# A change to a kernel

A Trainium2 kernel in raw Bass. Each change is traced through the code before it is run; then its result is given, and at the end why.

## The inputs

From the reference program:

~~~python
D_MODEL = 1024
BATCH = 1
SEQ = 256
DEPTH = 2
DEC_BATCH = 8
DEC_SEQ = 8
PAST_LEN = 2048
PAGE_SIZE = 128
N_PAIRS = DEPTH // 2
D_A = D_MODEL // 2
CONV_A = 31
D_INNER = D_MODEL
SSM_HEADDIM = 64
SSM_HEADS = D_INNER // SSM_HEADDIM
SSM_GROUPS = 2
SSM_STATE = 128
SSM_CONV = 4
CONV_DIM = D_INNER + 2 * SSM_GROUPS * SSM_STATE
SSD_CHUNK = 128
HEAD_DIM = 64
N_HEADS = (D_MODEL // 2) // HEAD_DIM
N_KV = 2
ROT_DIM = HEAD_DIM // 4
ROPE_THETA = 500000.0
IDX_HEADS = 4
IDX_DIM = 64
TOPK_MAX = 256
Q_BLOCK = 128
D_D = D_MODEL // 2
CONV_D = 3
D_FF = 2816
N_EXPERTS = 8
TOP_K = 2
EPS = 1e-6
NEG = -1e30
E_SPLIT = [D_A, D_A, D_INNER, CONV_DIM, SSM_HEADS]
O_SPLIT = [N_HEADS * HEAD_DIM, N_KV * HEAD_DIM, N_KV * HEAD_DIM, IDX_HEADS * IDX_DIM, IDX_DIM, IDX_HEADS, D_D, D_D, D_D]
E_IN = sum(E_SPLIT)
O_IN = sum(O_SPLIT)
E_MIX = D_A + D_INNER
O_MIX = N_HEADS * HEAD_DIM + D_D
kernel_name = 'hybrid_conformer_ssd_dsa_decoder_step'
F32 = jnp.float32
~~~

The reference program's inputs, by name, type and shape:

~~~text
x_prompt: float32 [1, 256, 1024]
x_sample: float32 [8, 8, 1024]
state_conv_a: float32 [1, 8, 30, 512]
state_ssm: float32 [1, 8, 16, 64, 128]
state_conv_b: float32 [1, 8, 3, 1536]
cache_k: float32 [1, 160, 128, 2, 64]
cache_v: float32 [1, 160, 128, 2, 64]
cache_kidx: float32 [1, 160, 128, 64]
state_conv_d: float32 [1, 8, 2, 512]
page_table: int32 [8, 16]
e_norm_mix: float32 [1, 1024]
e_w_in: float32 [1, 1024, 3600]
e_conv_a_w: float32 [1, 31, 512]
e_conv_a_b: float32 [1, 512]
e_ln_a_g: float32 [1, 512]
e_ln_a_b: float32 [1, 512]
e_conv_b_w: float32 [1, 4, 1536]
e_conv_b_b: float32 [1, 1536]
e_dt_bias: float32 [1, 16]
e_a_log: float32 [1, 16]
e_d_skip: float32 [1, 16]
e_ssm_norm: float32 [1, 1024]
e_w_out: float32 [1, 1536, 1024]
e_norm_ffn: float32 [1, 1024]
e_w_gate: float32 [1, 1024, 2816]
e_w_up: float32 [1, 1024, 2816]
e_w_down: float32 [1, 2816, 1024]
o_norm_mix: float32 [1, 1024]
o_w_in: float32 [1, 1024, 2628]
o_q_norm: float32 [1, 64]
o_k_norm: float32 [1, 64]
o_kidx_g: float32 [1, 64]
o_kidx_b: float32 [1, 64]
o_conv_d_w: float32 [1, 3, 512]
o_w_out: float32 [1, 1024, 1024]
o_norm_ffn: float32 [1, 1024]
o_w_router: float32 [1, 1024, 8]
o_b_router: float32 [1, 8]
o_we_gate: float32 [1, 8, 1024, 2816]
o_we_up: float32 [1, 8, 1024, 2816]
o_we_down: float32 [1, 8, 2816, 1024]
~~~

## The kernel

This version passes the check below. Parts that the changes do not touch are left out, as marked.

~~~python
from contextlib import ExitStack
import concourse.bass as bass
from concourse import mybir
from concourse.alu_op_type import AluOpType as ALU
F32 = mybir.dt.float32
F32R = mybir.dt.float32r
I32 = mybir.dt.int32
U32 = mybir.dt.uint32
ACT = mybir.ActivationFunctionType
AX = mybir.AxisListType.X
ds = bass.ds
P = 128
WORDS = 53184
KEPT = 34436
D = 1024
KD = D // P
SEQ = 256
NB = 8
NT = 8
NS = NB * NT
T = SEQ + NS
TILES = [(0, 0, P), (1, P, P), (2, 2 * P, NS)]
DA = 512
CA = DA // P
WA = 31
XC = 12
WB = 4
NH = 16
HP = 64
NG = 2
NST = 128
DFF = 2816
FS = 256
NSTEP = DFF // FS
NE = 8
PAST = 2048
PAGE = 128
N_POOL = 160
NPG = PAST // PAGE
KEYS = PAST + NT
TOPP = 64
TOPS = 256
EPS = 1e-6
NEG = -1e30
TAKEN = -3e38
CAP = 128
NBLOCK = -(-T // CAP)
NOVER = (2 * T - 1) // CAP
NQ = 8
HD = 64
E_IN = 2 * DA + D + XC * P + NH
O_IN = 512 + 128 + 128 + 256 + 64 + 4 + 3 * DA
CONST = {}
# ... lines 54 to 59 left out
NCONST = _at
# ... lines 61 to 63 left out
    def put(name, a):
        o, w = CONST[name]
        a = np.asarray(a, np.float32).reshape(a.shape[0], -1)
        c[:a.shape[0], o:o + a.shape[1]] = a
# ... lines 68 to 95 left out
RING = 0
SLOT = 4096
STEP = 8 * FS * 2 + 2 * D
NSLOT = 4
NSLOT0 = 3
TAIL = RING + 4 * SLOT
FIXED = RING + NSLOT * STEP
class Own:
    def __init__(self, eng, semaphore):
        self.eng, self.semaphore, self.n = eng, semaphore, 0
    def mark(self, ins):
        ins.then_inc(self.semaphore, 1)
        self.n += 1
    def wait(self, behind=0):
        if self.n > behind:
            self.eng.wait_ge(self.semaphore, self.n - behind)
    def link(self, ins):
        self.mark(ins)
        self.wait()
def step_program(nc, inp, out):
    with ExitStack() as ctx:
        arena = ctx.enter_context(nc.sbuf_tensor("arena", [P, KEPT], F32))
        with nc.sbuf_tensor("parts", [P, WORDS - KEPT], F32R) as parts:
            pass
        zone = ctx.enter_context(nc.sbuf_tensor("zone", [P, WORDS - KEPT], F32))
        psum = ctx.enter_context(nc.psum_tensor("psum", [P, 8 * 512], F32))
        sems = {}
        def sem(name):
            if name not in sems:
                sems[name] = ctx.enter_context(nc.semaphore(name))
            return sems[name]
        where = [FIXED]
        def at(off, *dims):
            n = 1
            for d in dims:
                n *= d
            if off >= KEPT:
                v = zone[:, off - KEPT:off - KEPT + n]
            else:
                assert off + n <= KEPT
                v = arena[:, off:off + n]
            if len(dims) == 2:
                v = v.rearrange("p (a b) -> p a b", a=dims[0])
            elif len(dims) == 3:
                v = v.rearrange("p (a b c) -> p a b c", a=dims[0], b=dims[1])
            elif len(dims) == 4:
                v = v.rearrange("p (a b c d) -> p a b c d", a=dims[0], b=dims[1], c=dims[2])
            return v
        def new(*dims):
            n = 1
            for d in dims:
                n *= d
            v = at(where[0], *dims)
            where[0] += n
            assert where[0] <= WORDS, where[0]
            return v
        def bank(i, *dims):
            v = psum[:, 512 * i:512 * i + 512]
            if dims:
                n = 1
                for d in dims:
                    n *= d
                v = psum[:, 512 * i:512 * i + n]
                if len(dims) == 2:
                    v = v.rearrange("p (a b) -> p a b", a=dims[0])
                elif len(dims) == 3:
                    v = v.rearrange("p (a b c) -> p a b c", a=dims[0], b=dims[1])
            return v
        const = new(NCONST)
        K = {n: const[:, o:o + w] for n, (o, w) in CONST.items()}
# ... lines 166 to 171 left out
        HEAD_ROW = FIXED + CONST["head_row"][0]
        x = new(3, D)
        HT = where[0]
        hT = new(KD, T)
# ... lines 176 to 187 left out
        FREE = where[0]
# ... lines 189 to 193 left out
        XBC = where[0]
        xbc_p = new(XC, WB - 1 + SEQ)
        xbc_s = new(XC, NB, WB - 1 + NT)
        Z = where[0]
        z = new(3, D)
        XT = where[0]
# ... lines 200 to 204 left out
        TMP = TAIL + XC * T + 3 * NG * NST
# ... lines 206 to 217 left out
        h_oldT = at(TAIL, D)
        p_state = at(TAIL, D)
        dA_rows = at(TAIL + D, D)
        c_pad = at(FREE + 4 * 286 + 4 * 8 * 38, NG, NB, NS)
        raw_dt = new(3, NH)
        dts, dA, dt_abs, dt_log = new(3, NH), new(3, NH), new(3, NH), new(3, NH)
        negcum, w_end, e_cum, e_last, neg_a, w_arg = [new(NH) for _ in range(6)]
        decs = new(KD, NB)
        w_dt = new(KD, NH)
        u_last = at(TMP + 2 * D, CA, NS)
        xbc_last = at(TMP + 2 * D + CA * NS, XC, NB * 3)
        tail_us, tail_up, tail_xp = at(XT, 512), at(XT + 512, 512), at(XT + 1024, XC * P)
        tail_xs = mixT[:, CA:CA + 5, :].rearrange("p a b -> p (a b)")[:, 0:XC * P]
        cumT = at(TMP + 3 * D, P)
        gs, gms, grs = new(2), new(2), new(2)
        silu_t = at(FREE, 2, T)
        ff = at(FREE + 2 * T, 4, T)
        def slot(s):
            o = RING + s * STEP
            return at(o, KD, FS), at(o + KD * FS, KD, FS), at(o + 2 * KD * FS, 2, D)
        where[0] = FREE
        qT = new(4, T)
        kkT = new(2, T)
        qiT = new(4, T)
        mix1T = new(KD, T)
        v_new = new(NB, P)
        q_blk = new(NB, 64)
        WORK = where[0]
        work_s = new(KEYS)
        bias_p = new(2, SEQ)
        rep = new(4, P)
        qi_b = new(NB, 32)
        ws = new(2, NS)
        best = new(8)
        mx, nmx, sums, rsum = new(8), new(8), new(8), new(8)
        qk_ss, qk_ms, qk_rs = new(30), new(30), new(30)
# ... lines 254 to 257 left out
        ZB = where[0]
# ... lines 259 to 273 left out
        KIDX = NPG * HD
# ... lines 275 to 278 left out
        K_AT = [RING + PAST * i for i in (0, 1, 4, 5, 8, 9)] + [HEAD_ROW, B3 + KEYS]
        V_AT = [RING + PAST * i for i in (2, 3, 6, 7, 10, 11)] + [B3 + KEYS + PAST, RING]
# ... lines 281 to 290 left out
        MH = FREE + 3 * NE * CAP + 6 * CAP
# ... lines 292 to 299 left out
        top_f = new(3, 8)
        counts, more, before = new(NE), [new(NE) for _ in range(NBLOCK - 1)], new(NE)
        upto = [new(16), new(16)]
        over_e, over_at, over_rank = new(NOVER + 1), new(NOVER), new(3, 1)
        over_i = new(NOVER + 1).bitcast(I32)
        gap, e_gap, g_one, g_two = new(3), new(3), new(3), new(3)
        pieces1 = [(5, 512, 512), (0, 1024, 68), (1, 0, 512), (2, 1092, 512), (3, 2116, 512), (4, 1604, 512)]
        PIECE1_AT = {5: 3 * SLOT, 0: 4 * SLOT, 1: 0, 2: SLOT, 3: 2 * SLOT, 4: 3 * SLOT}
        def piece1(p):
            return at(RING + PIECE1_AT[p], KD, 68 if p == 0 else 512)
        def out_piece(h):
            return at(RING + (2 + h) * SLOT, KD, 512)
        RSTD = [1, 5, 6, 9]
        ONCE = {
            "vector": ["dt_abs_ready", "dA_ready", "ua_centred", "var_ready", "ua_normed", "c_pad_ready", "dA_rows_ready",
                       "tok_cleared", "ki_centred", "din_free", "q_packed", "sc_p_taken", "work_s_ready",
                       "rep_ready", "cd_last_ready", "conv_d_ready", "q_blk_ready", "bias_s_ready", "routed_ready", "gap_ready", "over_ready"
                       ],
            "scalar": ["dt_log_ready", "neg_a_ready", "squares_ready", "std_ready", "decs_ready", "qk_squared", "ki_squared", "ws_ready",
                       "e_gap_ready"],
            "tensor": ["paramsT_mm", "dt_mm", "tails_mm", "mean_mm", "var_mm", "inter_mm", "dA_sum_mm", "stateT1_mm",
                       "wsT_mm", "isum_mm", "logits_mm", "rank_mm"],
        }
        done = {engine: 0 for engine in ONCE}
        def reached(name):
            for engine, names in ONCE.items():
                if name in names:
                    return sem(engine + "_reached"), names.index(name) + 1
        def reaches(name):
            for engine, names in ONCE.items():
                if name in names:
                    assert names[done[engine]] == name, name
                    done[engine] += 1
                    return sem(engine + "_reached"), 1
        def while_overflow(eng, body):
            eng.wait_ge(*reached("over_ready"))
            n = eng.value_load(over_i[0:1, NOVER:NOVER + 1], min_val=0, max_val=NOVER)
            with eng.Fori(0, NOVER) as w:
                with eng.If(w < n):
                    body(w)
# ... lines 340 to 346 left out
        def piece(n):
            return at(RING + (n % 4) * SLOT, 8, 512)
        @block.sync
        def _(sp):
            sp.dma_start(pages.bitcast(I32)[0:1, :], inp["page_table"].rearrange("b j -> (b j)").unsqueeze(0)
                         ).then_inc(sem("const_in"), 16)
            for i, (t, t0, n) in enumerate(TILES):
                src = inp["x_prompt"][0, t0:t0 + n, :] if t < 2 else inp["x_sample"].rearrange("b t d -> (b t) d")
                sp.dma_start(x[0:n, t, :], src).then_inc(sem("x_in"), 16)
            sp.dma_start(const, inp["constants"]).then_inc(sem("const_in"), 16)
            for n, (name, k0, nk, c0, nc_) in enumerate(pieces0):
# ... lines 358 to 365 left out
            def ff_step(names, e, j):
                s_ = j % (NSLOT0 if e is None else NSLOT)
                g, u, dn = slot(s_)
                for dst, name, rows_ in ((g, names[0], False), (u, names[1], False), (dn, names[2], True)):
# ... lines 370 to 374 left out
                    else:
                        src = (w[j * FS:(j + 1) * FS, :].rearrange("(k p) n -> p k n", p=P) if rows_ else
                               w[:, j * FS:(j + 1) * FS].rearrange("(k p) n -> p k n", p=P))
                    sp.dma_start(dst, src).then_inc(sem(f"weights{s_}"), 16)
            def load_pages(b, buffers, source):
                with sp.Fori(0, NPG // 4) as j4:
                    for u in range(4):
                        page = sp.value_load(pages.bitcast(I32)[0:1, ds(j4 * 4 + (u + b * NPG), 1)], min_val=0,
                                             max_val=N_POOL - 1)
                        for buffer, name in zip(buffers, source):
                            src = inp[name][0, ds(page, 1)]
                            src = src.rearrange("a p d -> p a d" if name == "cache_kidx" else "a p g d -> p a (g d)")
                            sp.dma_start(buffer[b][:, ds(j4 * 4 + u, 1), :], src).then_inc(sem(f"pages_in{b // 2}"), 16)
            sp.wait_ge(sem("const_in"), 32)
            for j in range(NSTEP):
                if j < NSLOT0:
                    sp.wait_ge(sem("mix_out_mm"), 5 if j == 0 else 8)
                else:
                    sp.wait_ge(sem("ff_used"), j - NSLOT0 + 1)
                ff_step(("e_w_gate", "e_w_up", "e_w_down"), None, j)
                if j >= NSTEP - NB:
                    load_pages(j - (NSTEP - NB), (kidx,), ("cache_kidx",))
            for (p, c0, nc_), (signal, last) in zip(pieces1, (("ff_used", 9), ("ff_used", 9), ("ff_used", 10), ("ff_used", 11),
                                                              ("ff_used", 11), ("tok_mm", 3))):
                sp.wait_ge(sem(signal), last)
                sp.dma_start(piece1(p)[:, :, 0:nc_], inp["o_w_in"][0, :, c0:c0 + nc_].rearrange("(k p) n -> p k n", p=P)
                             ).then_inc(sem(f"piece{p}"), 16)
# ... lines 402 to 414 left out
            for h in range(2):
                w = inp["o_w_out"][0, :, 512 * h:512 * h + 512]
                dst = out_piece(h)
                for g in range(2):
                    sp.dma_start(dst[64 * g:64 * g + 64, 0:4, :],
                                 w[256 * g:256 * g + 256, :].rearrange("(r d) n -> d r n", d=HD)).then_inc(sem(f"out{h}"), 16)
                sp.dma_start(dst[:, 4:8, :], w[512:, :].rearrange("(k p) n -> p k n", p=P)).then_inc(sem(f"out{h}"), 16)
            moe_w = ("o_we_gate", "o_we_up", "o_we_down")
            for j, signal, last in ((3, "pv_mm", 6), (0, "pv_mm", NB), (1, "out1_mm", 3), (2, "out1_mm", 6)):
# ... lines 424 to 427 left out
                    sp.wait_ge(sem("ff_used"), e * NSTEP + NSTEP + j - 3)
                    ff_step(moe_w, e, j)
                for j, last in zip(range(4), (9, 10, 11, 8)):
                    sp.wait_ge(sem("ff_used"), e * NSTEP + NSTEP + last)
# ... lines 432 to 435 left out
                sp.wait_ge(sem("ff_used"), NE * NSTEP + j - 3)
                ff_step(moe_w, NE - 1, j)
            def overflow(w):
                e = sp.value_load(over_i[0:1, ds(w, 1)], min_val=0, max_val=NE - 1)
                sp.wait_ge(sem("moe_down_mm"), w + NE)
                for j in range(NSTEP):
                    if j >= NSLOT:
                        sp.wait_ge(sem("ff_used"), w * NSTEP + NE * NSTEP + NSTEP + j - 3)
                    ff_step(moe_w, e, j)
# ... lines 445 to 447 left out
            def load(dst, src, signal):
                pool.dma_start(dst, src).then_inc(sem(signal), 16)
# ... lines 450 to 463 left out
            def rsqrt(dst, src, n, count):
                pool.wait_ge(sem("ms_ready"), count)
                pool.tensor_tensor(dst, src, K["half"][:, 0:1].to_broadcast([P, n]) if n > 3 else K["half"][:, 0:n],
                                   ALU.pow).then_inc(sem("rstd_ready"), 1)
# ... lines 468 to 491 left out
                        pool.wait_ge(sem("h_new_ready"), KD * (b + 1))
# ... lines 493 to 497 left out
            pool.wait_ge(sem("ff_used"), NSTEP)
# ... lines 499 to 524 left out
            pool.wait_ge(sem("h_stored0"), 64)
# ... lines 526 to 530 left out
        def _(act):
            own = Own(act, sem("act_step"))
            def norm(k, xn=xn):
                for i, t0, n in TILES:
                    act.activation(xn[0:n, i, :], x[0:n, i, :], ACT.Square,
                                   accum_out=ss[0:n, i:i + 1]).then_inc(sem("ss_ready"), 1)
            def copy(dst, src, signal):
                act.activation(dst, src, ACT.Copy).then_inc(sem(signal), 1)
# ... lines 539 to 579 left out
            own.link(act.activation(dt_log, dt_abs, ACT.Exp, scale=-1.0))
            act.activation(dt_log, dt_log, ACT.Ln, bias=1.0).then_inc(*reaches("dt_log_ready"))
            act.wait_ge(sem("rows_in"), 16 * 10)
            own.link(act.activation(neg_a, rows["e_a_log"], ACT.Exp))
            act.activation(neg_a, neg_a, ACT.Copy, scale=-1.0).then_inc(*reaches("neg_a_ready"))
            for c in range(XC):
                act.wait_ge(sem("conv_b_ready"), c + 1)
                act.activation(xbcT[:, c, :], xbcT[:, c, :], ACT.Silu).then_inc(sem("xbcT_ready"), 1)
            act.wait_ge(*reached("ua_centred"))
            act.activation(squares, ua, ACT.Square).then_inc(*reaches("squares_ready"))
            act.wait_ge(*reached("var_ready"))
            act.activation(small[2], small[1], ACT.Sqrt).then_inc(*reaches("std_ready"))
            act.wait_ge(*reached("ua_normed"))
            for c in range(CA):
# ... lines 594 to 605 left out
            for i, t0, n in TILES:
# ... lines 607 to 620 left out
                if i == 2:
                    act.wait_ge(*reached("dA_sum_mm"))
                    act.activation(decs, bank(0)[:, 0:64].rearrange("p (c b) -> p c b", c=KD),
                                   ACT.Exp).then_inc(*reaches("decs_ready"))
                    for b in range(NB):
                        if b == 0:
                            act.wait_ge(sem("p_ssmT_mm"), 2)
                        for g in range(2):
                            act.wait_ge(sem("h_oldT_mm"), 2 * b + g + 1)
                            if b:
                                act.wait_ge(sem("inter_acc"), 2 * b - 1 + g)
                            copy(h_oldT[:, 512 * g:512 * g + 512], bank(4 + g), "h_oldT_ready")
                act.wait_ge(sem("y_ready"), i + 1)
                for g in range(2):
                    act.activation(xdt[0:n, 8 * g:8 * g + 8, :], y[0:n, 8 * g:8 * g + 8, :], ACT.Square,
                                   accum_out=gs[0:n, g:g + 1]).then_inc(sem("gs_ready"), 1)
            act.wait_ge(sem("x_ready"), 6)
            norm(1)
            def silu(dst, src, gate_mm, done, value):
                act.wait_ge(sem(gate_mm), value)
                act.activation(dst, src, ACT.Silu).then_inc(sem(done), 1)
            for m in range(2 * NSTEP):
                if m >= 2:
                    act.wait_ge(sem("ff_ready"), m - 1)
                silu(silu_t[:, m % 2, :], bank(6)[:, 0:T], "ff_gate_mm", "ff_silu", m + 1)
            act.wait_ge(sem("x_ready"), 12)
            norm(2)
            act.wait_ge(*reached("tok_cleared"))
            for g in range(7):
                act.wait_ge(sem("tok_mm"), min(g + 1, 4) if g < 4 else g + 1)
                if g < 3:
                    n = TILES[g][2]
                    copy(tok[0:n, g, 512:1024], bank(g)[0:n, :], "tok_ready")
                elif g == 3:
                    copy(tok[:, 0:2, 1024:1092], bank(3, 2, 68), "tok_ready")
                    copy(tok[0:NS, 2, 1024:1092], bank(3)[0:NS, 136:204], "tok_ready")
                else:
                    n = TILES[g - 4][2]
                    copy(tok[0:n, g - 4, 0:512], bank(g)[0:n, :], "tok_ready")
            act.wait_ge(sem("tok_ready"), 8)
            act.activation(squares1, tok[:, :, 0:640], ACT.Square).then_inc(*reaches("qk_squared"))
            act.wait_ge(*reached("ki_centred"))
            act.activation(rope_t[0].rearrange("p a b c -> p a (b c)")[:, :, 0:64], tok[:, :, 1024:1088],
                           ACT.Square).then_inc(*reaches("ki_squared"))
            copy(v_tok, tok[:, :, 640:768], "v_ready")
            act.activation(w_idx, tok[:, :, 1088:1092], ACT.Copy,
# ... lines 667 to 675 left out
            copy(cd_s[:, :, :, 0:2], bank(7)[:, 0:64].rearrange("p (c b t) -> p c b t", c=CA, b=NB), "halo1_ready")
            act.wait_ge(*reached("din_free"))
            for c in range(CA):
                act.wait_ge(sem("din_mm"), c + 1)
# ... lines 680 to 686 left out
            for b in range(NB):
# ... lines 688 to 692 left out
                if b % 4 == 3:
                    act.wait_ge(sem("dots_mm"), b + 1)
                    if b == 3:
                        act.wait_ge(*reached("sc_p_taken"))
                    for odd in range(2):
                        act.activation(relu_s[b // 4][:, 0:PAST].rearrange("p (a o k) -> p a o k", o=2, k=P)[:, :, odd, :],
                                       psum[:, 1024 * odd:1024 * odd + 1024].rearrange("p (a k) -> p a k", k=P), ACT.Relu)
                    act.activation(relu_s[b // 4][:, PAST:], bank(4)[:, 0:NT], ACT.Relu).then_inc(sem("relu_s_ready"), 1)
            act.wait_ge(*reached("wsT_mm"))
            act.activation(ws, bank(7, 2, NS), ACT.Copy).then_inc(*reaches("ws_ready"))
            act.wait_ge(sem("tails1_mm"), 2)
            copy(tail_dp[0:2, :], bank(7)[0:2, :], "tails1_ready")
# ... lines 705 to 716 left out
            def turn_keys(rows_):
                for b in rows_:
                    for g in range(4):
                        act.wait_ge(sem("kT_mm"), 4 * b + g + 1)
                        copy(k_T[b][:, 512 * g:512 * g + 512], bank(5 + g % 2), "kT_ready")
# ... lines 722 to 746 left out
            def expert(n, y_out):
                for m in range(2 * NSTEP):
                    act.wait_ge(sem("ff_ready"), n * 2 * NSTEP + 2 * NSTEP + m - 1)
                    silu(moe_silu[:, m % 2, :], bank(2 + 2 * (m % 2))[:, 0:CAP], "ff_gate_mm", "ff_silu",
                         n * 2 * NSTEP + 2 * NSTEP + m + 1)
                act.wait_ge(sem("moe_down_mm"), n + 1)
                act.activation(y_out, bank(1)[0:CAP].unsqueeze(1), ACT.Copy).then_inc(sem("moe_y1"), 1)
            with act.Fori(0, NE) as e:
                expert(e, moe_y[0:CAP, ds(e, 1), 512:1024])
            def overflow(w):
                n = w + NE
                act.wait_ge(sem("selT_mm"), n + 1)
                copy(selT[0:CAP, 0, :], bank(4)[0:CAP, 0:T], "selT_ready")
                expert(n, moe_y[0:CAP, 1:2, 512:1024])
            while_overflow(act, overflow)
        @block.tensor
        def _(pe):
            def mm(dst, w, m, start, stop):
                return pe.matmul(dst, w, m, start=start, stop=stop)
            def norm(k, xn=xn):
                for i, t0, n in TILES:
                    pe.wait_ge(sem("xn_ready"), 3 * k + i + 1)
                    for g in range(2):
                        for c in range(4):
                            ins = pe.transpose(bank(2 * i + g, 4, n)[:, c, :],
                                               xn[0:n, i, (4 * g + c) * P:(4 * g + c + 1) * P], ident[0:n, 0:n])
                        ins.then_inc(sem("xnT_mm"), 1)
# ... lines 774 to 796 left out
            pe.wait_ge(sem("hT_ready"), 6)
            pe.wait_ge(sem("halo_ready"), 9)
            def arrived(n):
                pe.wait_ge(sem(f"piece{n % 4}"), 16 * (n // 4 + 1))
# ... lines 801 to 869 left out
            for i, t0, n in TILES:
# ... lines 871 to 918 left out
                if i == 2:
# ... lines 920 to 923 left out
                    ins.then_inc(*reaches("dA_sum_mm"))
                    pe.wait_ge(*reached("decs_ready"))
                    for b in range(NB):
                        pe.wait_ge(sem(f"h_old{b % 2}"), 16 * (b // 2 + 1))
# ... lines 928 to 944 left out
                            pe.wait_ge(sem("h_new_ready"), KD * b)
# ... lines 946 to 952 left out
                    pe.wait_ge(sem("h_new_ready"), KD * NB)
                for g in range(2):
                    for c in range(4):
                        ins = pe.transpose(bank(g, 4, n)[:, c, :], y[0:n, 8 * g + 2 * c:8 * g + 2 * c + 2, :], ident[0:n, 0:n])
                    ins.then_inc(sem("yT_mm"), 1)
            pe.wait_ge(sem("mixT_ready"), 6)
            pe.wait_ge(sem("ya_ready"), CA)
            for h in range(2):
                for q in range(2):
                    n_ = 7 + 2 * h + q
                    arrived(n_)
                    for i, t0, n in TILES:
                        for k in range(8 if q == 0 else 4):
                            ins = mm(bank(3 * h + i)[0:n, :], mixT[:, 8 * q + k, t0:t0 + n], piece(n_)[:, k, :],
                                     q == 0 and k == 0, q == 1 and k == 3)
                        if q or i == 2:
                            ins.then_inc(sem("mix_out_mm"), 1)
            norm(1)
            pe.wait_ge(sem("hT_ready"), 12)
            for m in range(2 * NSTEP + 1):
                if m < 2 * NSTEP:
                    j, q = m // 2, m % 2
                    g, u, dn = slot(j % NSLOT0)
                    if q == 0:
                        pe.wait_ge(sem(f"weights{j % NSLOT0}"), 48 * (j // NSLOT0 + 1))
                    for w, b_, signal in ((g, 6, "ff_gate_mm"), (u, 7, "ff_up_mm")):
                        if m:
                            pe.wait_ge(sem("ff_silu" if b_ == 6 else "ff_ready"), m)
                        for k in range(KD):
                            ins = mm(bank(b_)[:, 0:T], w[:, k, q * P:(q + 1) * P], hT[:, k, :], k == 0, k == KD - 1)
                        ins.then_inc(sem(signal), 1)
                if m:
                    c = m - 1
                    dn = slot((c // 2) % NSLOT0)[2]
                    pe.wait_ge(sem("ff_ready"), m)
                    for i, t0, n in TILES:
                        for h in range(2):
                            ins = mm(bank(2 * i + h)[0:n, :], ff[:, c % 4, t0:t0 + n], dn[:, c % 2, 512 * h:512 * h + 512],
                                     c == 0, c == 2 * NSTEP - 1)
                    if c % 2:
                        ins.then_inc(sem("ff_used"), 1)
            norm(2)
            pe.wait_ge(sem("hT_ready"), 18)
            pe.wait_ge(sem("states_in"), 64)
            for c in range(CA):
                ins = pe.transpose(bank(7)[:, 16 * c:16 * c + 16], state_d[0:16, c * P:(c + 1) * P], ident[0:16, 0:16])
            ins.then_inc(*reaches("stateT1_mm"))
            for (p, c0, nc_), b0, step in zip(pieces1[:3], (0, 3, 4), (1, 0, 1)):
                pe.wait_ge(sem(f"piece{p}"), 16 * (3, 3, 3, 2, 0, 0)[p] + 16)
                for i, t0, n in TILES:
                    dst = bank(b0 + i * step)[0:n, 0:512] if step else bank(3)[0:n, 68 * i:68 * i + 68]
                    for k in range(KD):
                        ins = mm(dst, hT[:, k, t0:t0 + n], piece1(p)[:, k, 0:nc_], k == 0, k == KD - 1)
                    if step or i == 2:
                        ins.then_inc(sem("tok_mm"), 1)
            def channels(p, b0, signal, free):
                pe.wait_ge(sem(f"piece{p}"), 16 * (3, 3, 3, 2, 0, 0)[p] + 16)
                for c in range(CA):
                    if free:
                        pe.wait_ge(*free(c))
                    for k in range(KD):
                        ins = mm(bank(b0 + c)[:, 0:T], piece1(p)[:, k, c * P:(c + 1) * P], hT[:, k, :], k == 0, k == KD - 1)
                    ins.then_inc(sem(signal), 1)
            channels(2, 0, "din_mm", lambda c: (sem("tok_ready"), (1, 2, 3, 5)[c]))
            pe.wait_ge(sem("tok_ready"), 8)
# ... lines 1018 to 1030 left out
            for i in range(2):
# ... lines 1032 to 1034 left out
                ins.then_inc(sem("idx_p_mm"), 1)
            pe.wait_ge(*reached("q_packed"))
            pe.wait_ge(sem("relu_p_ready"), 2)
            for b in range(NB):
# ... lines 1039 to 1060 left out
            ins.then_inc(*reaches("wsT_mm"))
            pe.wait_ge(*reached("ws_ready"))
            pe.wait_ge(sem("relu_s_ready"), 2)
            for c in range(5):
# ... lines 1065 to 1067 left out
            ins.then_inc(*reaches("isum_mm"))
            pe.wait_ge(*reached("work_s_ready"))
            channels(3, 4, "cg_mm", None)
            channels(4, 0, "bg_mm", None)
# ... lines 1072 to 1106 left out
            def turn_keys(rows_):
                for b in rows_:
                    pe.wait_ge(sem(f"pages_in{b // 2}"), (2 + 4) * 16 * NPG)
                    for g in range(4):
                        if 4 * b + g >= 2:
                            pe.wait_ge(sem("kT_ready"), 4 * b + g - 1)
                        for c in range(4):
                            ins = pe.transpose(bank(5 + g % 2, 4, P)[:, c, :], k_pages[b][:, 4 * g + c, :], ident)
                        ins.then_inc(sem("kT_mm"), 1)
            def scores(q):
                pe.wait_ge(sem("kT_ready"), 8 * q + 8)
                if q:
                    pe.wait_ge(sem("exp_ready"), q)
                for b in (2 * q, 2 * q + 1):
                    r0 = 64 * (b % 2)
                    for c in range(4):
                        pe.matmul(bank(c)[r0:r0 + 64, :], q_blk[:, b, :], k_T[b][:, 512 * c:512 * c + 512], start=True,
                                  stop=False, skip_group_check=True)
                    pe.matmul(bank(4)[r0:r0 + 64, 0:NT], q_blk[:, b, :], kkT[:, 0, SEQ + NT * b:SEQ + NT * b + NT],
                              start=True, stop=False, skip_group_check=True)
            def mask(q):
                for c in range(5):
                    w = 512 if c < 4 else NT
                    ins = pe.matmul(bank(c)[:, 0:w], rep[0:NS, q, :], work_s[0:NS, 512 * c:512 * c + w], start=False,
                                    stop=True, skip_group_check=True)
                ins.then_inc(sem("masked_mm"), 1)
# ... lines 1133 to 1177 left out
            pe.wait_ge(sem("hT_ready"), 24)
# ... lines 1179 to 1192 left out
            def gather(n, e, banks_):
                pe.wait_ge(sem("sel_ready"), 3 * n + 3)
                for g in range(2):
                    for c in range(4):
                        for i, t0, rows_ in TILES:
                            ins = mm(bank(banks_ + g, 4, P)[:, c, 0:CAP], xn3[0:rows_, i, (4 * g + c) * P:(4 * g + c + 1) * P],
                                     sel[0:rows_, i, e, :], i == 0, i == 2)
                    ins.then_inc(sem("moe_h_mm"), 1)
            def turn_sel(n, e, b_):
                pe.wait_ge(sem("gated_ready"), 3 * n + 3)
                for i, t0, rows_ in TILES:
                    ins = pe.transpose(bank(b_)[0:CAP, t0:t0 + rows_], sel[0:rows_, i, e, :], ident[0:rows_, 0:rows_])
                ins.then_inc(sem("selT_mm"), 1)
            def back(experts):
                for i, t0, rows_ in TILES:
                    for h in range(2):
                        for q, (e, at_) in enumerate(experts):
                            ins = mm(bank(2 + 2 * i + h)[0:rows_, :], selT[0:CAP, e, t0:t0 + rows_],
                                     moe_y[0:CAP, at_, 512 * h:512 * h + 512], q == 0, q == len(experts) - 1)
                        ins.then_inc(sem("back_mm"), 1)
# ... lines 1213 to 1232 left out
                            pe.wait_ge(sem("ff_ready"), n * 2 * NSTEP + 2 * NSTEP + m - 1)
# ... lines 1234 to 1241 left out
                        pe.wait_ge(sem("ff_ready"), n * 2 * NSTEP + 2 * NSTEP + m)
# ... lines 1243 to 1246 left out
                                ins.then_inc(sem("ff_used"), 1)
# ... lines 1248 to 1254 left out
            def overflow(w):
                n = w + NE
                pe.wait_ge(sem("y_out_ready"), 6 * w + 6)
                gather(n, 0, 2)
                turn_sel(n, 0, 4)
                pe.wait_ge(sem("moe_h_ready"), 2 * n + 2)
                pe.wait_ge(sem("selT_ready"), n + 1)
                expert(n, lambda k: moe_h[:, 0, k, :])
                pe.wait_ge(sem("moe_y0"), n + 1)
                pe.wait_ge(sem("moe_y1"), n + 1)
                back([(0, 1)])
            while_overflow(pe, overflow)
        @block.vector
        def _(dve):
            own = Own(dve, sem("dve_step"))
            def norm(k, gain, xn=xn):
                dve.wait_ge(sem("ss_ready"), 3 * (k + 1))
                dve.tensor_scalar(ms, ss, 1.0 / D, EPS, ALU.mult, ALU.add).then_inc(sem("ms_ready"), 1)
                dve.wait_ge(sem("rstd_ready"), RSTD[k])
                for i, t0, n in TILES:
                    dve.tensor_scalar(xn[0:n, i, :], x[0:n, i, :], rstd[0:n, i:i + 1], None,
                                      ALU.mult).then_inc(sem("xn_ready"), 1)
                if k == 0:
                    dve.wait_ge(sem("params_ready"), 3)
                for i, t0, n in TILES:
                    for g in range(2):
                        dve.wait_ge(sem("xnT_mm"), 6 * k + 2 * i + g + 1)
                        dve.tensor_tensor(hT[:, 4 * g:4 * g + 4, t0:t0 + n], bank(2 * i + g, 4, n),
                                          gain[:, 4 * g:4 * g + 4].unsqueeze(2).to_broadcast([P, 4, n]),
                                          ALU.mult).then_inc(sem("hT_ready"), 1)
# ... lines 1285 to 1309 left out
            def tokens(a, c):
                return a[:, c, 0:SEQ], a[:, c, SEQ:T].rearrange("p (b t) -> p b t", b=NB)
# ... lines 1312 to 1330 left out
            dve.tensor_scalar(var, bank(4)[:, 0:T], 1.0 / DA, EPS, ALU.mult, ALU.add).then_inc(*reaches("var_ready"))
            dve.wait_ge(*reached("std_ready"))
            own.link(dve.reciprocal(r, r))
            dve.tensor_tensor(ua, ua, r.unsqueeze(1).to_broadcast([P, CA, T]), ALU.mult).then_inc(*reaches("ua_normed"))
            dve.wait_ge(sem("x_tok_ready"), 9)
            for i, t0, n in TILES:
                xt = x_tok[0:n, i, :].rearrange("p (h q) -> p h q", h=NH)
                def per_head(a):
                    return a[0:n].unsqueeze(2).to_broadcast([n, NH, HP])
# ... lines 1340 to 1375 left out
                else:
                    for b in range(NB):
# ... lines 1378 to 1381 left out
                        if b == 0:
                            dve.wait_ge(*reached("decs_ready"))
                            dve.wait_ge(sem("p_ssm_stored"), 16)
                        if b >= 2:
                            dve.wait_ge(sem(f"h_stored{b % 2}"), 16 * (b // 2))
                        dve.wait_ge(sem(f"h_old{b % 2}"), 16 * (b // 2 + 1))
                        dve.wait_ge(sem("h_add_mm"), b + 1)
# ... lines 1389 to 1391 left out
                                                     ).then_inc(sem("h_new_ready"), 1)
# ... lines 1393 to 1416 left out
                for g in range(2):
                    ins = dve.tensor_scalar(y[0:n, 8 * g:8 * g + 8, :], y[0:n, 8 * g:8 * g + 8, :], grs[0:n, g:g + 1],
                                            None, ALU.mult)
                ins.then_inc(sem("yn_ready"), 1)
                for g in range(2):
                    dve.wait_ge(sem("yT_mm"), 2 * i + g + 1)
                    dve.tensor_tensor(mixT[:, 4 + 4 * g:8 + 4 * g, t0:t0 + n], bank(g, 4, n),
                                      vecD[:, 4 * g:4 * g + 4, 2:3].to_broadcast([P, 4, n]), ALU.mult
                                      ).then_inc(sem("mixT_ready"), 1)
            for h in range(2):
                for i, t0, n in TILES:
                    dve.wait_ge(sem("mix_out_mm"), 4 * h + 2 + i)
                    v = x[0:n, i, 512 * h:512 * h + 512]
                    dve.tensor_tensor(v, v, bank(3 * h + i)[0:n, :], ALU.add).then_inc(sem("x_ready"), 1)
            norm(1, vecD[:, :, 1])
            for m in range(2 * NSTEP):
                dve.wait_ge(sem("ff_up_mm"), m + 1)
                dve.wait_ge(sem("ff_silu"), m + 1)
                dve.tensor_tensor(ff[:, m % 4, :], silu_t[:, m % 2, :], bank(7)[:, 0:T], ALU.mult).then_inc(sem("ff_ready"), 1)
            def residual(first_bank, order, mm_signal, done):
                for q, (i, h) in enumerate(order):
                    n = TILES[i][2]
                    if mm_signal:
                        dve.wait_ge(sem(mm_signal), q + 1)
                    v = x[0:n, i, 512 * h:512 * h + 512]
                    dve.tensor_tensor(v, v, bank(first_bank + q)[0:n, :], ALU.add).then_inc(sem(done), 1)
            dve.wait_ge(sem("ff_used"), NSTEP)
            residual(0, [(i, h) for i in range(3) for h in range(2)], None, "x_ready")
            norm(2, vecD[:, :, 3])
            dve.memset(tok[:, 2, :], 0.0).then_inc(*reaches("tok_cleared"))
            dve.wait_ge(sem("tok_ready"), 8)
            ki = tok[:, :, 1024:1088]
            own.link(dve.reduce_sum(ki_s, ki, AX))
            own.link(dve.tensor_scalar(ki_s, ki_s, 1.0 / HD, None, ALU.mult))
            dve.tensor_tensor(ki, ki, ki_s.unsqueeze(2).to_broadcast([P, 3, HD]), ALU.subtract).then_inc(*reaches("ki_centred"))
            dve.wait_ge(*reached("ki_squared"))
            own.link(dve.reduce_sum(ki_v, rope_t[0].rearrange("p a b c -> p a (b c)")[:, :, 0:64], AX))
            dve.tensor_scalar(ki_ms, ki_v, 1.0 / HD, EPS, ALU.mult, ALU.add).then_inc(sem("ms_ready"), 1)
            dve.wait_ge(*reached("qk_squared"))
            own.link(dve.reduce_sum(qk_ss, squares1.rearrange("p a (h d) -> p (a h) d", d=HD), AX))
            dve.tensor_scalar(qk_ms, qk_ss, 1.0 / HD, EPS, ALU.mult, ALU.add).then_inc(sem("ms_ready"), 1)
            dve.wait_ge(sem("rstd_ready"), 7)
# ... lines 1459 to 1491 left out
            dve.wait_ge(sem("rotT_mm"), 9)
            dve.memset(cd_p[:, :, 0:2], 0.0).then_inc(*reaches("din_free"))
            dve.wait_ge(sem("rotT_ready"), 9)
            dve.wait_ge(sem("v_ready"), 2)
            dve.tensor_copy(qi_b.rearrange("p b (h t) -> p b h t", h=4),
                            qiT[:, :, SEQ:T].rearrange("p h (b t) -> p b h t", b=NB)).then_inc(*reaches("q_packed"))
            for g in range(2):
                dve.tensor_tensor(rep[0:NS, g, :].rearrange("p (b h t) -> p b h t", b=4, h=4),
# ... lines 1500 to 1502 left out
            def choose(work, count, between=None):
                for n in range(count // 8):
                    own.link(dve.max(best[0:work.shape[0]], work))
                    own.link(dve.match_replace(work, best[0:work.shape[0]], work, TAKEN))
                    if between and n in between:
                        between[n]()
# ... lines 1509 to 1519 left out
            own.link(dve.tensor_scalar(bias_p, sc_p, -2e38, NEG, ALU.is_gt, ALU.mult))
            dve.tensor_tensor(bias_p, bias_p, causal, ALU.min).then_inc(*reaches("sc_p_taken"))
            dve.wait_ge(*reached("sc_p_taken"))
            dve.wait_ge(*reached("isum_mm"))
            own.link(dve.tensor_copy(work_s[0:NS, :], psum[0:NS, 0:KEYS]))
            own.link(dve.tensor_tensor(work_s[0:NS, PAST:], work_s[0:NS, PAST:], K["new_ok"][0:NS], ALU.mult))
            dve.tensor_tensor(work_s[0:NS, PAST:], work_s[0:NS, PAST:], K["new_neg"][0:NS], ALU.add).then_inc(*reaches("work_s_ready"))
            dve.wait_ge(*reached("wsT_mm"))
            dve.tensor_copy(rep[0:NS].rearrange("p q (b g t) -> p (q b) g t", b=2, g=8),
# ... lines 1529 to 1559 left out
            def prompt_max(i):
                dve.wait_ge(sem("s_p_mm"), i + 1)
                if i:
                    dve.wait_ge(sem("pt_prompt_mm"), 4)
                own.link(dve.tensor_tensor(probs_p, psum[:, 0:8 * SEQ].rearrange("p (h k) -> p h k", h=8),
                                           bias_p[:, i, :].unsqueeze(1).to_broadcast([P, 8, SEQ]), ALU.add))
                dve.reduce_max(mx, probs_p, AX).then_inc(sem("s_p_taken"), 1)
                dve.wait_ge(sem("s_p_taken"), i + 1)
                dve.tensor_scalar(nmx, mx, -HD ** -0.5, None, ALU.mult).then_inc(sem("nmx_p_ready"), 1)
            def prompt_probs(i):
                dve.wait_ge(sem("exp_p_ready"), i + 1)
                own.link(dve.reciprocal(rsum, sums))
                dve.tensor_tensor(probs_p, probs_p, rsum.unsqueeze(2).to_broadcast([P, 8, SEQ]), ALU.mult
                                  ).then_inc(sem("probs_p_ready"), 1)
# ... lines 1574 to 1577 left out
            def row_max(q):
                dve.wait_ge(sem("masked_mm"), q + 1)
                own.link(dve.reduce_max(mx[:, 0:1], psum[:, 0:KEYS], AX))
                dve.tensor_scalar(nmx[:, 0:1], mx[:, 0:1], -HD ** -0.5, None, ALU.mult).then_inc(sem("nmx_ready"), 1)
# ... lines 1582 to 1656 left out
            def slots(rank_of, weight, e, done):
                for i, t0, n in TILES:
                    dve.tensor_scalar(sel[0:n, i, e, :], K["slots"][0:n, 0:CAP], rank_of(i)[0:n], weight(i)[0:n],
                                      ALU.is_equal, ALU.mult).then_inc(sem(done), 1)
            def column(a, e):
                return lambda i: a[:, i, e:e + 1] if isinstance(e, int) else a[:, i, ds(e, 1)]
            def slot_features(n, e, banks_):
                for g in range(2):
                    dve.wait_ge(sem("moe_h_mm"), 2 * n + g + 1)
                    dve.tensor_tensor(moe_h[:, e, 4 * g:4 * g + 4, :], bank(banks_ + g, 4, P)[:, :, 0:CAP],
                                      vecD[:, 4 * g:4 * g + 4, 4:5].to_broadcast([P, 4, CAP]), ALU.mult
                                      ).then_inc(sem("moe_h_ready"), 1)
            def expert(n, y_out):
                for m in range(2 * NSTEP):
                    dve.wait_ge(sem("ff_up_mm"), n * 2 * NSTEP + 2 * NSTEP + m + 1)
                    dve.wait_ge(sem("ff_silu"), n * 2 * NSTEP + 2 * NSTEP + m + 1)
                    dve.tensor_tensor(moe_ff[:, m % 4, :], moe_silu[:, m % 2, :], bank(3 + 2 * (m % 2))[:, 0:CAP],
                                      ALU.mult).then_inc(sem("ff_ready"), 1)
                dve.wait_ge(sem("moe_down_mm"), n + 1)
                dve.tensor_copy(y_out, bank(0)[0:CAP].unsqueeze(1)).then_inc(sem("moe_y0"), 1)
# ... lines 1677 to 1703 left out
INS = ['x_prompt', 'x_sample', 'state_conv_a', 'state_ssm', 'state_conv_b', 'cache_k', 'cache_v', 'cache_kidx',
# ... lines 1705 to 1708 left out
OUTS = [("y_prompt", (1, SEQ, D)), ("y_sample", (NB, NT, D)), ("p_conv_a", (1, 1, WA - 1, DA)),
# ... lines 1710 to 1714 left out
def kernel(**inputs):
# ... lines 1716 to 1722 left out
    inp = {n: nc.dram_tensor(n, a.shape, mybir.dt.from_np(a.dtype), kind="ExternalInput").ap()
           for n, a in arrays.items()}
    out = {n: nc.dram_tensor(n, s, F32, kind="ExternalOutput").ap() for n, s in OUTS}
# ... lines 1726 to 1729 left out
~~~

## The check

Each version is built for the chip and then run in the instruction-level simulator with its race detector on. The run must end, and the outputs must be finite and agree with the reference within bounds. A version can fail by a data race, a semaphore race, a deadlock, NaN or inf, wrong values, a read of memory that it has not written, or a refusal by the build. The simulator fills memory that was never written with NaN and refuses most reads of bytes that still belong to an earlier tile.

## Change 1, to the kernel above

~~~diff
--- before.py
+++ after.py
@@ -230,11 +230,39 @@
         tail_xs = mixT[:, CA:CA + 5, :].rearrange("p a b -> p (a b)")[:, 0:XC * P]
         cumT = at(TMP + 3 * D, P)
         gs, gms, grs = new(2), new(2), new(2)
-        silu_t = at(FREE, 2, T)
-        ff = at(FREE + 2 * T, 4, T)
+        silu_t = at(HT, 2, T)
+        ff = at(HT + 2 * T, T)
+        where_part = [0]
+        def new_parts(*dims):
+            n = 1
+            for d in dims:
+                n *= d
+            both = []
+            for _ in range(2):
+                v = parts[:, where_part[0]:where_part[0] + n]
+                where_part[0] += n
+                both.append(v.rearrange("p (a b) -> p a b", a=dims[0]) if len(dims) == 2 else
+                            v.rearrange("p (a b c) -> p a b c", a=dims[0], b=dims[1]) if len(dims) == 3 else v)
+            return both
+        x_parts = new_parts(KD, T)
+        gu_parts = [new_parts(2, KD, P) for _ in range(2)]
+        down_parts = [new_parts(D) for _ in range(2)]
+        ff_parts = [new_parts(T) for _ in range(2)]
+        CHUNKS = 2 * NSTEP
+        SPLITS = [("gu", 0), ("gu", 1), ("down", 0)]
+        for m in range(CHUNKS):
+            SPLITS += [("gu", m + 2)] * (m + 2 < CHUNKS) + [("down", m + 1)] * (m + 1 < CHUNKS)
+        def split_at(kind, m):
+            return SPLITS.index((kind, m)) + 1
         def slot(s):
             o = RING + s * STEP
             return at(o, KD, FS), at(o + KD * FS, KD, FS), at(o + 2 * KD * FS, 2, D)
+        def to_split(kind, m):
+            g, u, dn = slot(m // 2 % NSLOT0)
+            q = m % 2
+            if kind == "down":
+                return [(dn[:, q, :], down_parts[q][0], down_parts[q][1])]
+            return [(w[:, :, q * P:(q + 1) * P], gu_parts[q][0][:, i], gu_parts[q][1][:, i]) for i, w in enumerate((g, u))]
         where[0] = FREE
         qT = new(4, T)
         kkT = new(2, T)
@@ -312,10 +340,10 @@
         RSTD = [1, 5, 6, 9]
         ONCE = {
             "vector": ["dt_abs_ready", "dA_ready", "ua_centred", "var_ready", "ua_normed", "c_pad_ready", "dA_rows_ready",
-                       "tok_cleared", "ki_centred", "din_free", "q_packed", "sc_p_taken", "work_s_ready",
+                       "x_lo_ready", "tok_cleared", "ki_centred", "din_free", "q_packed", "sc_p_taken", "work_s_ready",
                        "rep_ready", "cd_last_ready", "conv_d_ready", "q_blk_ready", "bias_s_ready", "routed_ready", "gap_ready", "over_ready"
                        ],
-            "scalar": ["dt_log_ready", "neg_a_ready", "squares_ready", "std_ready", "decs_ready", "qk_squared", "ki_squared", "ws_ready",
+            "scalar": ["dt_log_ready", "neg_a_ready", "squares_ready", "std_ready", "decs_ready", "x_hi_ready", "qk_squared", "ki_squared", "ws_ready",
                        "e_gap_ready"],
             "tensor": ["paramsT_mm", "dt_mm", "tails_mm", "mean_mm", "var_mm", "inter_mm", "dA_sum_mm", "stateT1_mm",
                        "wsT_mm", "isum_mm", "logits_mm", "rank_mm"],
@@ -639,10 +667,31 @@
             def silu(dst, src, gate_mm, done, value):
                 act.wait_ge(sem(gate_mm), value)
                 act.activation(dst, src, ACT.Silu).then_inc(sem(done), 1)
-            for m in range(2 * NSTEP):
+            act.wait_ge(sem("hT_ready"), 12)
+            for b in range(2):
+                act.wait_ge(sem(f"h_stored{b}"), 64)
+            act.activation(x_parts[0], hT, ACT.Copy).then_inc(*reaches("x_hi_ready"))
+            def split_hi(kind, m):
+                if kind == "gu":
+                    if m % 2 == 0:
+                        act.wait_ge(sem(f"weights{m // 2 % NSLOT0}"), 48 * (m // 2 // NSLOT0 + 1))
+                    if m >= 2:
+                        act.wait_ge(sem("ff_up_mm"), m - 1)
+                elif m >= 2:
+                    act.wait_ge(sem("ff_down_mm"), m - 1)
+                for src, upper, _ in to_split(kind, m):
+                    ins = act.activation(upper, src, ACT.Copy)
+                ins.then_inc(sem("split_hi"), 1)
+            for kind, m in SPLITS[:3]:
+                split_hi(kind, m)
+            for m in range(CHUNKS):
                 if m >= 2:
                     act.wait_ge(sem("ff_ready"), m - 1)
                 silu(silu_t[:, m % 2, :], bank(6)[:, 0:T], "ff_gate_mm", "ff_silu", m + 1)
+                if m + 2 < CHUNKS:
+                    split_hi("gu", m + 2)
+                if m + 1 < CHUNKS:
+                    split_hi("down", m + 1)
             act.wait_ge(sem("x_ready"), 12)
             norm(2)
             act.wait_ge(*reached("tok_cleared"))
@@ -968,29 +1017,30 @@
                         if q or i == 2:
                             ins.then_inc(sem("mix_out_mm"), 1)
             norm(1)
-            pe.wait_ge(sem("hT_ready"), 12)
-            for m in range(2 * NSTEP + 1):
-                if m < 2 * NSTEP:
-                    j, q = m // 2, m % 2
-                    g, u, dn = slot(j % NSLOT0)
-                    if q == 0:
-                        pe.wait_ge(sem(f"weights{j % NSLOT0}"), 48 * (j // NSLOT0 + 1))
-                    for w, b_, signal in ((g, 6, "ff_gate_mm"), (u, 7, "ff_up_mm")):
+            pe.wait_ge(*reached("x_lo_ready"))
+            def three(dst, w, a, start, stop):
+                mm(dst, w[0], a[0], start, False)
+                mm(dst, w[0], a[1], False, False)
+                return mm(dst, w[1], a[0], False, stop)
+            for m in range(CHUNKS + 1):
+                if m < CHUNKS:
+                    pe.wait_ge(sem("split_lo"), split_at("gu", m))
+                    for i, b_, signal in ((0, 6, "ff_gate_mm"), (1, 7, "ff_up_mm")):
                         if m:
                             pe.wait_ge(sem("ff_silu" if b_ == 6 else "ff_ready"), m)
                         for k in range(KD):
-                            ins = mm(bank(b_)[:, 0:T], w[:, k, q * P:(q + 1) * P], hT[:, k, :], k == 0, k == KD - 1)
+                            ins = three(bank(b_)[:, 0:T], [v[:, i, k, :] for v in gu_parts[m % 2]],
+                                        [v[:, k, :] for v in x_parts], k == 0, k == KD - 1)
                         ins.then_inc(sem(signal), 1)
                 if m:
                     c = m - 1
-                    dn = slot((c // 2) % NSLOT0)[2]
                     pe.wait_ge(sem("ff_ready"), m)
+                    pe.wait_ge(sem("split_lo"), split_at("down", c))
                     for i, t0, n in TILES:
                         for h in range(2):
-                            ins = mm(bank(2 * i + h)[0:n, :], ff[:, c % 4, t0:t0 + n], dn[:, c % 2, 512 * h:512 * h + 512],
-                                     c == 0, c == 2 * NSTEP - 1)
-                    if c % 2:
-                        ins.then_inc(sem("ff_used"), 1)
+                            ins = three(bank(2 * i + h)[0:n, :], [v[:, t0:t0 + n] for v in ff_parts[c % 2]],
+                                        [v[:, 512 * h:512 * h + 512] for v in down_parts[c % 2]], c == 0, c == CHUNKS - 1)
+                    ins.then_inc(sem("ff_down_mm"), 1)
             norm(2)
             pe.wait_ge(sem("hT_ready"), 18)
             pe.wait_ge(sem("states_in"), 64)
@@ -1429,10 +1479,33 @@
                     v = x[0:n, i, 512 * h:512 * h + 512]
                     dve.tensor_tensor(v, v, bank(3 * h + i)[0:n, :], ALU.add).then_inc(sem("x_ready"), 1)
             norm(1, vecD[:, :, 1])
-            for m in range(2 * NSTEP):
+            dve.wait_ge(*reached("x_hi_ready"))
+            dve.wait_ge(sem("hT_ready"), 12)
+            dve.tensor_tensor(x_parts[1], hT, x_parts[0].bitcast(F32), ALU.subtract).then_inc(*reaches("x_lo_ready"))
+            def split_lo(kind, m):
+                dve.wait_ge(sem("split_hi"), split_at(kind, m))
+                parts_ = to_split(kind, m)
+                for n, (src, upper, rest) in enumerate(parts_):
+                    ins = dve.tensor_tensor(rest, src, upper.bitcast(F32), ALU.subtract)
+                ins.then_inc(sem("split_lo"), 1)
+                if kind == "down" and m % 2:
+                    dve.wait_ge(sem("split_lo"), split_at(kind, m))
+                    dve.sem_inc(sem("ff_used"), 1)
+            for kind, m in SPLITS[:3]:
+                split_lo(kind, m)
+            for m in range(CHUNKS):
                 dve.wait_ge(sem("ff_up_mm"), m + 1)
                 dve.wait_ge(sem("ff_silu"), m + 1)
-                dve.tensor_tensor(ff[:, m % 4, :], silu_t[:, m % 2, :], bank(7)[:, 0:T], ALU.mult).then_inc(sem("ff_ready"), 1)
+                if m >= 2:
+                    dve.wait_ge(sem("ff_down_mm"), m - 1)
+                own.link(dve.tensor_tensor(ff, silu_t[:, m % 2, :], bank(7)[:, 0:T], ALU.mult))
+                own.link(dve.tensor_copy(ff_parts[m % 2][0], ff))
+                dve.tensor_tensor(ff_parts[m % 2][1], ff, ff_parts[m % 2][0].bitcast(F32), ALU.subtract
+                                  ).then_inc(sem("ff_ready"), 1)
+                if m + 2 < CHUNKS:
+                    split_lo("gu", m + 2)
+                if m + 1 < CHUNKS:
+                    split_lo("down", m + 1)
             def residual(first_bank, order, mm_signal, done):
                 for q, (i, h) in enumerate(order):
                     n = TILES[i][2]
@@ -1440,7 +1513,7 @@
                         dve.wait_ge(sem(mm_signal), q + 1)
                     v = x[0:n, i, 512 * h:512 * h + 512]
                     dve.tensor_tensor(v, v, bank(first_bank + q)[0:n, :], ALU.add).then_inc(sem(done), 1)
-            dve.wait_ge(sem("ff_used"), NSTEP)
+            dve.wait_ge(sem("ff_down_mm"), CHUNKS)
             residual(0, [(i, h) for i in range(3) for h in range(2)], None, "x_ready")
             norm(2, vecD[:, :, 3])
             dve.memset(tok[:, 2, :], 0.0).then_inc(*reaches("tok_cleared"))
~~~

### Trace

1. The diff, hunk by hunk.
 - Buffers: `silu_t` and `ff` move from FREE to HT (over `hT`), and `ff` shrinks from 4 slots to one. F32R views over `parts` are added: `x_parts`, `gu_parts`, `down_parts`, `ff_parts`. `SPLITS`, `split_at` and `to_split` are added.
 - ONCE: `x_lo_ready` (vector) and `x_hi_ready` (scalar) are added.
 - ScalarE: copies `hT` to `x_parts[0]`, and adds `split_hi` around the silu loop.
 - TensorE: three matmuls replace each one in banks 0-7. It waits on `split_lo`, increments `ff_down_mm`, and no longer increments `ff_used` here.
 - VectorE: `x_parts[1]`, `split_lo`, `ff_used` through `sem_inc`, and `ff_parts`.
 - Residual: waits `ff_down_mm` at CHUNKS instead of `ff_used`.

2. Space. `x_parts` take 2·2560 = 5120 words. `gu_parts` take 2·2·2048 = 8192. `down_parts` take 2·2·1024 = 4096. `ff_parts` take 2·2·320 = 1280. The sum is 18688. `parts` has 53184 − 34436 = 18748 words, so 60 words (240 bytes) remain per partition. It fits. `parts` is released before `zone` is allocated with the same size, so the two share bytes by design.

3. Does `silu_t` at HT destroy `hT` while it is still needed? `hT` is 2560 words; `silu_t` uses words 0-639 and `ff` 640-959. The readers of `hT` are now only the ScalarE copy and the VectorE subtract. The first silu waits `ff_gate_mm` 1. That matmul follows `pe.wait_ge(*reached("x_lo_ready"))`, which follows the subtract, which follows `x_hi_ready`. Both reads are finished. The next writer of `hT` is `norm(2)` on VectorE, after `ff_down_mm` 22, hence after every `ff_ready`. Closed on both ends.

4. ONCE order. `x_lo_ready` is reached after `dA_rows_ready` and before `tok_cleared`; `x_hi_ready` comes after `decs_ready` and before `qk_squared`. Both list positions match the code order, so the assertion `names[done[engine]] == name` holds.

5. First trips. SPLITS begins gu0, gu1, down0, then (m=0) gu2, down1, then (m=1) gu3, down2. It has 22 + 22 = 44 entries. `split_hi` for gu0 waits `weights0` at 48; gu1 and down0 use the same slot. VectorE reads the raw weights only after `split_hi`, so the DMA arrival is ordered through ScalarE. TensorE chunk 0 waits `split_lo` 1; both subtracts of gu0 precede that increment in VectorE's strict FIFO queue.

6. Reuse of the part buffers, middle trip m = 7. ScalarE runs `split_hi("gu", 9)`, which waits `ff_up_mm` 8: chunk 7, the last user of `gu_parts[1]`, is done, and its gate matmuls precede its up matmuls in TensorE order. `split_hi("down", 8)` waits `ff_down_mm` 7: chunk 6, the last user of `down_parts[0]`, is done. VectorE's lower halves follow by `split_hi`. For `ff_parts[1]` at m = 7, VectorE waits `ff_down_mm` 6, so chunk 5 is done. `silu_t` slot 1 at m = 7 waits `ff_ready` 6, so chunk 5 was consumed. All four are covered.

7. Is there a cycle? TensorE trip m needs gu m (split in trip m−2), `ff_silu` m, `ff_ready` m, and down m−1 (split in trip m−2). ScalarE's last wait in trip m is `ff_down_mm` m, given by TensorE trip m, which asks nothing of ScalarE beyond trip m−1's silu and trip m−2's splits. VectorE trip m waits `ff_up_mm` m+1, then its splits wait on ScalarE trip m. Weights: gu 6 (trip 4) needs slot 0 reloaded, hence `ff_used` 1, hence down1, split in trip 0. Every edge points backwards. Last trip, m = 21: no splits remain; TensorE trip 22 does down 21 with `ff_ready` 22 and brings `ff_down_mm` to 22. No cycle.

8. Is a ring slot released too early? `ff_used` now means that step j's down(2j+1) is split. gu(2j), gu(2j+1) and down(2j) precede that in SPLITS, and TensorE no longer reads the ring in this phase. The `sem_inc` is sequencer work, which the Trainium skill's PSUM page says can fire before an engine instruction completes; here `dve.wait_ge(sem("split_lo"), split_at(kind, m))` stands before it. The reloads and the `pieces1` loads write only ring words, so this release is right for them.

9. Two engines now increment `ff_used`: VectorE eleven times, then TensorE in the expert phase. TensorE's later increments follow VectorE work that comes after the eleventh `sem_inc`, so no value up to 11 can come from TensorE. The counts in later waits keep their base of 11.

10. Other waits on `ff_used`. `pool.wait_ge(sem("ff_used"), NSTEP)` is unchanged, yet 11 is now reached in VectorE trip 20, before TensorE has read `x_parts`, `gu_parts[1]` and `down_parts` for chunk 21. What that queue then writes is in lines 499-524, left out. A load into the zone there would race; one into the ring or below KEPT would not. Undecided from print.

11. `kidx` loads run during these steps. The printed lines do not give its address. `NSLOT0 = 3` leaves ring words 18432-24575 outside the slots in use, room for six of the eight 1024-word buffers; the other two are unseen. No printed line puts them in the zone.

12. Zone bytes overwritten by `x_parts[0]`. The mixer's readers on TensorE ended before `mix_out_mm`, hence before `hT_ready` 12. State stores are covered by the new waits on `h_stored0` and `h_stored1` at 64 (four stores of 16 each). The tail buffers at XT and in `mixT` look to be reused within the mixer (`x_tok`'s address and the store waits are unseen). `x_parts[0]` is written whole from a fully written `hT`.

13. Legality and values. TensorE reads SBUF f32r on both sides and writes fp32 to banks 0-7; each group has one `start`, on its first matmul, and one `stop`. Bank 6 is guarded by `ff_silu`, bank 7 by `ff_ready`. Gate and up share no bank with down. The products hi·hi, hi·lo and lo·hi lose only lo·lo. VectorE's chained reads in `ff` and `ff_parts` go through `own.link`.

14. Weighing. Every printed path is ordered and free of cycles, and the space fits. The riskiest new access is the reuse of `down_parts` and `gu_parts`, closed by `act.wait_ge(sem("ff_down_mm"), m - 1)` and `act.wait_ge(sem("ff_up_mm"), m - 1)`. The remaining doubt is the earlier `ff_used` 11 seen by the gpsimd queue, which would show as a data race if its unseen loads land in the zone. The forecast is a pass, with that reservation.

Verdict before the run: it passes the check (chance of passing: 60 in 100).

### Result

The version passed the check.

## Why change 1 passed

A near version failed with a data race:

~~~text
RaceCondition: Single-core race (core 0)
WRITE(parts) without proper synchronization with prior op READ(zone) that updates h_stored0 to 64, but this WRITE only waited on h_stored0 >= 48. The prior op is SDMA packets on SWDGE queue 0 (qPoolDynamic) engines 0,1,2,3,4,5,6,7,8,9,10,11,12,13,14,15 (#52 on engine 0).
Prior Instruction I-2949 :  PL DMACopy wait:S[h_new_ready]>=56 out=[dt.float32@s_ssm_set+786432:[[128, 128], [16384, 8], [1, 128]]] in=[dt.float32@zone_set+9528:[[18748, 128], [128, 8], [1, 128]]] queue=qPoolDynamic mode=Copy oob_is_err=True cce_op=AluOpType.bypass single_packet=False ant_dge_precooked=False  update:S[h_stored0]+=16
[cut]
~~~

From that version to this one:

~~~diff
--- before.py
+++ after.py
@@ -669,4 +669,6 @@
                 act.activation(dst, src, ACT.Silu).then_inc(sem(done), 1)
             act.wait_ge(sem("hT_ready"), 12)
+            for b in range(2):
+                act.wait_ge(sem(f"h_stored{b}"), 64)
             act.activation(x_parts[0], hT, ACT.Copy).then_inc(*reaches("x_hi_ready"))
             def split_hi(kind, m):
~~~

The riskiest point is the first write into each new buffer in `parts`. These buffers share their bytes with `zone`, and gpsimd DMAs may still be storing the mixer's new states from there.

The near version shows it. I-2949 waits `h_new_ready` >= 56, which is KD·7 and so b = 6. It reads zone words 9528 to 10551 of each partition and brings `h_stored0` to 64. By the allocation order, words 9216 to 11263 are `gu_parts[1][0]`, so the writer is likely the ScalarE copy in `split_hi("gu", 1)`; the message cuts its name. That write had seen only `h_stored0` >= 48, which matches `dve.wait_ge(sem(f"h_stored{b % 2}"), 16 * (b // 2))` at b = 6. That wait covers earlier stores, not the fourth.

The differing lines wait for 64 on both semaphores before `act.activation(x_parts[0], hT, ACT.Copy)`. Later ScalarE part writes follow in its strict FIFO queue (Trainium skill, PSUM page). VectorE's part writes follow through `x_hi_ready`, `split_hi` or `ff_silu`.

The rule is in the message: a write must be ordered after the DMA read, here by the value to which that read updates its semaphore, 64. The kernel before the change has the same stores, and its printed lines show no write through `parts`.

On a chip. No chip run of this version is shown, and a pass in the simulator leaves that open.

The trace in hindsight. Step 12 decided it: it names `h_stored0` and `h_stored1` at 64, four stores of 16 each. It treats them under the bytes of `x_parts[0]` (zone words 0 to 2559); the bytes the near version lost lie in `gu_parts[1][0]`, which the same waits cover. Step 14 ranks the reuse of `down_parts` and `gu_parts` as riskiest, although the near version broke at a write into `gu_parts[1][0]`, likely the first one.

Step 10 is too broad about loads outside the zone: `silu_t` and `ff` at HT are still in use after `ff_used` 11, so a load onto them would race as well. The recount agrees: 18688 words, 60 spare, 44 splits, trip 20 for `ff_used` 11.

Steps 10, 11 and part of 12 rested on left-out lines. The pass settles, for this simulator run, that the earlier `ff_used` 11, the `kidx` placement and the tail buffers cause no reported race.

To carry over. When a change writes new buffers over bytes that an earlier phase still stores by DMA, find the last store and check that the first new write waits, itself or through a chain, for that store's final semaphore value.
